# A change to a kernel

A Trainium2 kernel in raw Bass. Each change is traced through the code before it is run; then its result is given, and at the end why.

## The inputs

From the reference program:

~~~python
D_MODEL = 2048
BATCH = 1
SEQ = 256
DEPTH = 1
EPS = 1e-6
DA_HEADS = 8
DA_QK_DIM = 64
DA_V_DIM = 2 * DA_QK_DIM
ROPE_DIM = DA_QK_DIM // 4
ROPE_THETA = 500000.0
Q_BLOCK = 128
HG_HEADS = 8
HG_K_DIM = 128
HG_V_DIM = 128
HG_CHUNK = 64
DA_QK_W = DA_HEADS * 2 * DA_QK_DIM
DA_V_W = DA_HEADS * DA_V_DIM
HG_K_W = HG_HEADS * HG_K_DIM
HG_V_W = HG_HEADS * HG_V_DIM
SPLIT_SIZES = (DA_QK_W, DA_QK_W, DA_V_W, HG_K_W, HG_K_W, HG_K_W, HG_V_W, HG_V_W, D_MODEL, D_MODEL)
IN_W = sum(SPLIT_SIZES)
SPLIT_IDX = tuple(int(i) for i in np.cumsum(SPLIT_SIZES)[:-1])
PEER_HEADS = 8
PEER_N_KEYS = 128
PEER_N_EXPERTS = PEER_N_KEYS * PEER_N_KEYS
PEER_KEY_DIM = 256
PEER_HALF = PEER_KEY_DIM // 2
PEER_TOPK = 16
PEER_TOKEN_BLOCK = 128
kernel_name = "cond_hybrid_diffattn_hgrn2_peer_encoder"
_drawn_inputs = setup_inputs
def setup_inputs(seed: int = 0) -> dict:
    key = jax.random.key(seed)
    ks = jax.random.split(key, 26)
    f32 = jnp.float32
    nrm = lambda k, shape, s: jax.random.normal(k, shape, f32) * s
    gain = lambda k, shape: 1.0 + 0.02 * jax.random.normal(k, shape, f32)
    L, D = DEPTH, D_MODEL
    return {
        "x": nrm(ks[0], (BATCH, SEQ, D), 1.0),
        "c": nrm(ks[1], (BATCH, D), 1.0),
        "positions": jnp.broadcast_to(jnp.arange(SEQ, dtype=jnp.int32), (BATCH, SEQ)),
        "w_ada": nrm(ks[2], (L, D, 6 * D), 0.5 * D ** -0.5),
        "b_ada": nrm(ks[3], (L, 6 * D), 0.01),
        "norm1_g": gain(ks[4], (L, D)),
        "w_in": nrm(ks[5], (L, D, IN_W), D ** -0.5),
        "diff_lq1": nrm(ks[6], (L, DA_QK_DIM), 0.1),
        "diff_lk1": nrm(ks[7], (L, DA_QK_DIM), 0.1),
        "diff_lq2": nrm(ks[8], (L, DA_QK_DIM), 0.1),
        "diff_lk2": nrm(ks[9], (L, DA_QK_DIM), 0.1),
        "diff_subln_g": gain(ks[10], (L, DA_V_DIM)),
        "hgrn_lb_fwd": nrm(ks[11], (L + 1, HG_K_W), 0.1),
        "hgrn_lb_bwd": nrm(ks[12], (L + 1, HG_K_W), 0.1),
        "hgrn_norm_g": gain(ks[13], (L, HG_V_DIM)),
        "w_branch_attn": nrm(ks[14], (L, DA_V_W, D), DA_V_W ** -0.5),
        "w_branch_hgrn": nrm(ks[15], (L, HG_V_W, D), HG_V_W ** -0.5),
        "w_out": nrm(ks[16], (L, D, D), D ** -0.5),
        "norm2_g": gain(ks[17], (L, D)),
        "peer_wq": nrm(ks[18], (L, D, PEER_HEADS * PEER_KEY_DIM), D ** -0.5),
        "peer_keys1": nrm(ks[19], (L, PEER_HEADS, PEER_N_KEYS, PEER_HALF), PEER_HALF ** -0.5),
        "peer_keys2": nrm(ks[20], (L, PEER_HEADS, PEER_N_KEYS, PEER_HALF), PEER_HALF ** -0.5),
        "peer_u": nrm(ks[21], (L, PEER_N_EXPERTS, D), D ** -0.5),
        "peer_v": nrm(ks[22], (L, PEER_N_EXPERTS, D), PEER_HEADS ** -0.5),
        "final_norm_g": gain(ks[23], (D,)),
    }
def setup_inputs(seed=0):
    import zlib
    import numpy as np
    out = dict(_drawn_inputs(seed))
    spreads = {}
    factors = {'b_ada': 5.29,
     'norm1_g': 8.0,
     'diff_lq1': 64.0,
     'diff_lk1': 64.0,
     'diff_lq2': 6.32,
     'diff_lk2': 64.0,
     'diff_subln_g': 64.0,
     'hgrn_lb_fwd': 8.0,
     'hgrn_lb_bwd': 8.0,
     'hgrn_norm_g': 21.405,
     'norm2_g': 51.49,
     'final_norm_g': 8.188}
    for name, (base, spread) in spreads.items():
        noise = np.random.default_rng([zlib.crc32(name.encode()), seed]).standard_normal(out[name].shape)
        drawn = base * np.exp(spread * noise) if base else spread * noise
        out[name] = __import__('jax').numpy.asarray(drawn.astype(out[name].dtype))
    for name, factor in factors.items():
        out[name] = (out[name] * factor).astype(out[name].dtype)
    return out
~~~

## The kernel

This version passes the check below. Parts that the changes do not touch are left out, as marked.

~~~python
from contextlib import ExitStack
import concourse.bass as bass
import numpy as np
from concourse import mybir
F32 = mybir.dt.float32
F32R = mybir.dt.float32r
I32 = mybir.dt.int32
U32 = mybir.dt.uint32
ACT = mybir.ActivationFunctionType
ALU = mybir.AluOpType
AX = mybir.AxisListType.X
P = 128
D = 2048
T = 256
KT = D // P
TT = T // P
EPS = 1e-6
NQ = 4
KQ = KT // NQ
HEADS = 8
L = 64
# ... lines 22 to 26 left out
ROPE = 16
FRONT_C0 = 0
# ... lines 29 to 36 stand in the diff
C_W = 642
def layer(nc, a, x1_keep, s_keep, out):
# ... lines 39 to 49 left out
    def S(name):
        if name not in sems:
            sems[name] = ctx.enter_context(nc.semaphore(name))
        return sems[name]
    with ctx:
# ... lines 55 to 58 left out
        hhi = place("hhi", [P, KT, T], F32R)
        hlo = place("hlo", [P, KT, T], F32R)
        ones = place("ones", [P, P])
        ident = place("ident", [P, P])
        iota = place("iota", [P, P])
        ada = place("ada", [P, 6, KT])
        bada = place("bada", [P, 6, KT])
        gains = place("gains", [P, 3, KT])
        a1 = place("a1", [P, KT])
        a2 = place("a2", [P, KT])
        cs = place("cs", [P, KT])
# ... lines 70 to 72 left out
        ssq = place("ssq", [P, T])
        rstd = place("rstd", [P, T])
# ... lines 75 to 77 left out
        xT = place("xT", [P, KT, T])
        acc = place("acc", [P, 3, D])
# ... lines 80 to 111 left out
        qk = place("qk", [P, 2, T])
# ... lines 113 to 121 left out
        sq = place("sq", [P, 2, T])
        hr = place("hr", [P, 2, KQ, T])
        top[0] = after_sg - 4 * KT * 2 * T
        xsq = place("xsq", [P, KT, T])
# ... lines 126 to 151 left out
        hr2 = place("hr2", [P, 2, KQ, T])
# ... lines 153 to 158 left out
        G = place("G", [P, T, P], at=gate_at)
# ... lines 160 to 168 left out
        ps = [ctx.enter_context(nc.psum_tensor(f"ps{i}", [P, 512], F32)) for i in range(8)]
# ... lines 170 to 175 left out
        split = S("split")
        pe_read = S("pe_read")
        def load(sp, c0, per, i, pos, halves):
            for half in range(2):
                sp.wait_ge(split, c0 + 0 + 3 * c0 + 4 * per * i + 4 * pos + 2 * half + 2)
                sp.dma_start(raw[:, pos % 2, 2 * half:2 * half + 2, :], halves[half])\
                  .then_inc(raw_full[2 * (pos % 2) + half], 16)
        def landed(eng, c0, per, i, pos, half):
            eng.wait_ge(raw_full[2 * (pos % 2) + half], 16 * (c0 // 2 + pos // 2 + 1) + 16 * (per // 2) * i)
        def hi(act, c0, per, i, pos, w, q):
            if q % 2 == 0:
                landed(act, c0, per, i, pos, q // 2)
            act.wait_ge(pe_read, 4 * w + q + 1)
            act.activation(whi[:, q, :], raw[:, pos % 2, q, :], ACT.Copy).then_inc(hi_ready, 1)
        def lo(dve, pos, w, q):
# ... lines 191 to 200 stand in the diff
        def multiply(pe, c, q, out_ps, xh, xl, kt0=0, first=True, last=True):
            pe.wait_ge(split, 4 * c + q + 9)
            for k in range(KQ):
                w = slice(k * P, (k + 1) * P)
                begin, end = first and k == 0, last and k == KQ - 1
                pe.matmul(out_ps, wlo[:, q, w], xh[:, kt0 + k, :], start=begin, stop=False)
                pe.matmul(out_ps, whi[:, q, w], xl[:, kt0 + k, :], start=False, stop=False)
                mm = pe.matmul(out_ps, whi[:, q, w], xh[:, kt0 + k, :], start=False, stop=end)
            mm.then_inc(pe_read, 1)
# ... lines 210 to 218 left out
        def loop(eng, n, body):
            body(0, True)
            with eng.Fori(1, n) as i:
                body(i, False)
        w_halves = lambda t, i: [t[bass.ds(i, 1), :, 1024 * h:1024 * h + 1024].rearrange("a p n -> (a p) n") for h in range(2)]
        ada_rows = a["w_ada"].rearrange("(k p) n -> k p n", p=P)
        ada_halves = lambda k, s: [ada_rows[bass.ds(k, 1), :, s * D + 1024 * h:s * D + 1024 * h + 1024]
# ... lines 226 to 228 left out
        HQ, FF, FB, HI, DQ, DK, DV, HG = range(8)
        def main_pos(j):
            return 3 * (j // 2) + 2 * (j % 2)
# ... lines 232 to 249 stand in the diff
                    w1, st1 = HEAD_W[2 * j + 1]
                    load(sp, MAIN_C0, MAIN_K, h, 3 * j, w_halves(a["w_in"], st0 * h + w0))
                    load(sp, MAIN_C0, MAIN_K, h, 3 * j + 1, ada_halves(2 * h + j % 2, 2 + j // 2))
                    load(sp, MAIN_C0, MAIN_K, h, 3 * j + 2, w_halves(a["w_in"], st1 * h + w1))
# ... lines 254 to 268 stand in the diff
                for j in range(ROUTE_K):
                    load(sp, U_C0, ROUTE_K, i, j, w_halves(a["u"], ROUTE_K * i + j))
# ... lines 271 to 292 left out
            for g in range(NQ):
                sp.wait_ge(S("y_ready"), g + 1)
                sp.dma_start(out[:, KQ * T * g:KQ * T * (g + 1)],
                             x1[:, KQ * g:KQ * (g + 1), :].rearrange("p k t -> p (k t)")).then_inc(S("stored"), 16)
            sp.wait_ge(S("stored"), 16 * NQ)
        @block.gpsimd
        def _(pool):
# ... lines 300 to 307 stand in the diff
                for d in range(2):
                    for half in range(2):
                        v = atm[half * L:half * L + L, d, :, :]
                        sgn = 1 if d == 0 else -1
# ... lines 312 to 327 stand in the diff
                    pool.wait_ge(S("idf_made"), i + 1)
# ... lines 329 to 332 left out
        def _(act):
# ... lines 334 to 358 left out
            def evac(h, j, dst):
                multiplied(act, 12 * h + j)
                act.activation(dst, ps[j % 2][:, 0:T], ACT.Copy).then_inc(S("evac"), 1)
            def gate_evac(h, j):
                n = j - 8
                evac(h, j, sg[:, bass.ds(2 * h + n // 2, 1), n % 2, :].rearrange("p a t -> p (a t)"))
# ... lines 365 to 380 stand in the diff
                if not first:
# ... lines 382 to 385 left out
                act.activation(hq[:, :], ps[0][:, 0:T], ACT.Copy).then_inc(S("evac"), 1)
# ... lines 387 to 391 left out
                act.activation(fE[:, 0, :], ps[1][:, 0:T], ACT.Sigmoid).then_inc(S("evac"), 1)
                split_hi(3)
                multiplied(act, 12 * h + FB)
                act.activation(fE[:, 1, :], ps[0][:, 0:T], ACT.Sigmoid).then_inc(S("evac"), 1)
                split_hi(4, (0, 1))
                act.wait_ge(S("f_ready"), h + 1)
# ... lines 398 to 421 stand in the diff
                act.wait_ge(S("v_turned"), h + 1)
# ... lines 423 to 431 left out
                for t in range(TT):
                    for m in range(2):
                        n = 2 * t + m
                        act.activation(pr[:, t, m, :], sc_ps[m][:, t * T:(t + 1) * T], ACT.Exp, bias=sm[:, n:n + 1],
# ... lines 436 to 447 stand in the diff
                                   accum_out=sm[:, 18 + t:19 + t]).then_inc(S("ao_sq"), 1)
# ... lines 449 to 455 stand in the diff
            sigmoids(HEADS - 1)
            attention_hi(HEADS - 1)
            hgrn_hi(HEADS - 1)
            def y_hi(n_done, slot, n):
                act.wait_ge(S("y_ready_raw"), n_done)
                act.activation(at(hhi, n), yv[:, slot, :], ACT.Copy).then_inc(S("y_hi"), 1)
            def branch(i, first):
                for j in range(2):
                    for q in range(NQ):
                        hi(act, BR_C0, 2, i, j, BR_W0 + 2 * i + j, q)
                    if j == 1:
                        y_hi(2 * i + 1, 0, 2 * i)
# ... lines 468 to 488 stand in the diff
                multiplied(act, n_w)
                act.wait_ge(S("sc_done"), n_scores)
                act.activation(qp[:, j, :], ps[j][:, 0:T], ACT.Copy).then_inc(S("qp_ready"), 1)
            def copy_scores(n):
# ... lines 493 to 513 stand in the diff
                slot = (j - 1) % 2
# ... lines 515 to 517 left out
                act.wait_ge(S(f"s_kept{slot}"), 16 * pair + 16)
                act.activation(sgel[:, slot, :], ps[slot][:, 0:T], ACT.Gelu).then_inc(S("s_gelu"), 1)
                return n, slot
            def keep(n, slot):
                act.wait_ge(S("s_gelu"), n + 3)
                dst = s_keep[n] if isinstance(n, int) else s_keep[bass.ds(n, 1)].rearrange("a p t -> (a p) t")
# ... lines 524 to 589 left out
        def _(pe):
            def column_sums(s, col, bank, n):
                for k in range(KT):
                    mm = pe.matmul(ps[bank][:, 16 * n + k:16 * n + k + 1], acc[:, col, k * P:(k + 1) * P], ones[:, 0:1],
                                   start=True, stop=True)
                mm.then_inc(S("ada_sums"), 1)
            pe.sem_inc(pe_read, 4)
            pe.wait_ge(S("ones_set"), 2)
            pe.wait_ge(S("xsq"), 1)
# ... lines 599 to 607 stand in the diff
            def outputs_back(h):
# ... lines 609 to 614 left out
            def head(h, first):
                w = 12 * h
                def chunk(j, qs=range(4)):
                    c = MAIN_C0 + MAIN_K * h + main_pos(j)
                    if 0 in qs:
                        pe.wait_ge(S("evac"), w + j + 1)
                    for q in qs:
                        if first and j == 0:
                            pe.wait_ge(S("h1_lo"), q + 1)
                        multiply(pe, c, q, ps[j % 2][:, 0:T], hhi, hlo, kt0=KQ * q, first=q == 0, last=q == 3)
# ... lines 625 to 632 left out
                for j in range(1, 5):
                    chunk(j)
# ... lines 635 to 641 stand in the diff
                        n = 2 * t + d
                        mm = pe.transpose(ps[2][:, n * P:(n + 1) * P], fL[:, d, t * P:(t + 1) * P], ident[:, :])
                mm.then_inc(S("ku_turned"), 1)
                for d in range(2):
                    for c in range(NC):
                        t, half = c // 2, (c % 2) * L
                        for s in range(2):
                            s0 = c * L + s * L // 2
                            lo_t, hi_t = (s * L // 2, L) if d == 0 else (0, (s + 1) * L // 2)
                            mm = pe.matmul(ps[3][half + s * L // 2:half + (s + 1) * L // 2,
                                                 d * P + t * L + lo_t:d * P + t * L + hi_t],
# ... lines 653 to 659 stand in the diff
                pe.matmul(ps[7][:, :], perm[:, :], qk[:, :, :].rearrange("p a n -> p (a n)"), start=True, stop=True)\
# ... lines 661 to 663 left out
                for d in range(2):
                    for n in range(3):
                        c = n if d == 0 else NC - 1 - n
                        t, half = c // 2, (c % 2) * L
# ... lines 668 to 690 left out
                for t in range(TT):
                    for m in range(2):
                        mm = pe.matmul(sc_ps[m][:, t * T:(t + 1) * T], qk[m * 64:m * 64 + 64, 0, t * P:(t + 1) * P],
# ... lines 694 to 708 stand in the diff
                    for k in range(TT):
# ... lines 710 to 722 stand in the diff
                for j in range(2):
                    pe.wait_ge(S("z_read"), 2 * i + j + 1)
                    for q in range(NQ):
# ... lines 726 to 741 stand in the diff
                pe.wait_ge(S("sc_kept"), n + 1)
                for t in range(TT):
                    for m in range(2):
                        key = keys[:, m, bass.ds(n, 1), :].rearrange("p a n -> p (a n)")
                        mm = pe.matmul(ps[2][:, (2 * t + m) * P:(2 * t + m + 1) * P], qp[:, m, t * P:(t + 1) * P], key,
                                       start=True, stop=True, skip_group_check=True)
# ... lines 748 to 763 stand in the diff
                n = at0 + per * i + j
# ... lines 765 to 816 left out
        def _(dve):
# ... lines 818 to 824 left out
            dve.tensor_scalar(ce[:, :], ce[:, :], 1.0, None, ALU.add).then_inc(S("cs_step"), 1)
            dve.wait_ge(S("cs_step"), 1)
# ... lines 827 to 839 stand in the diff
# ... lines 840 to 856 left out
            dve.tensor_tensor(lb[:, :, :], lbs[:, :, :], lbt[:, :, 0, :], ALU.subtract).then_inc(S("lb_step"), 1)
            dve.wait_ge(S("lb_step"), 6)
            dve.tensor_scalar(lbm[:, :, :], lb[:, :, :], -1.0, 1.0, ALU.mult, ALU.add).then_inc(S("lb_step"), 1)
            dve.wait_ge(S("lam_exp"), 1)
# ... lines 861 to 867 stand in the diff
# ... lines 868 to 885 left out
            ang_step(dve.tensor_tensor(ang[:, :], ang[:, :], ropc[:, :], ALU.add))
# ... lines 887 to 902 stand in the diff
                   .then_inc(S("ada_read"), 1)
            def gain(name, dst, scale, which):
# ... lines 905 to 911 stand in the diff
            dve.wait_ge(S("h1_gain"), 2)
# ... lines 913 to 919 stand in the diff
# ... lines 920 to 936 left out
            def head(h, first):
                def chunk(j, qs=range(4)):
                    for q in qs:
                        if first and j == 0:
                            if q >= 2:
                                dve.wait_ge(S("h1_lo"), q - 1)
                            for k in range(KQ):
                                n = KQ * q + k
                                dve.tensor_scalar(hr[:, q % 2, k, :], xsq[:, n, :], a1[:, n:n + 1], ada[:, 0, n:n + 1],
                                                  ALU.mult, ALU.add).then_inc(S("h1_made"), 1)
                            dve.wait_ge(S("h1_made"), KQ * q + KQ)
                            dve.wait_ge(S("h1_hi"), KQ * q + KQ)
# ... lines 949 to 955 stand in the diff
                                      cs[:, bass.ds(2 * h + n % 2, 1)])
# ... lines 957 to 969 left out
                dve.wait_ge(S("evac"), 12 * h + FB + 3)
                for d in range(2):
                    dve.tensor_scalar(fF[:, d, :], fE[:, d, :], lbm[:, d, bass.ds(h, 1)], lb[:, d, bass.ds(h, 1)],
# ... lines 973 to 979 stand in the diff
                dve.tensor_tensor_scan(fE[:, 1, ::-1], scanm[:, :], fF[:, 1, ::-1], 0.0, ALU.mult, ALU.add)\
                   .then_inc(S("scanned"), 1)
                dve.wait_ge(S("scanned"), 2 * h + 2)
                for d in range(2):
# ... lines 984 to 987 left out
                    dve.tensor_tensor(fM[:, d, :].rearrange("p (c l) -> p c l", l=L), b, wide(b[:, :, mid:mid + 1]),
# ... lines 989 to 996 stand in the diff
# ... lines 997 to 999 left out
                for d in range(2):
# ... lines 1001 to 1010 stand in the diff
# ... lines 1011 to 1013 left out
                dve.tensor_tensor(qk[:, :, :], qk[:, :, :], tab(ropc), ALU.mult).then_inc(S("rope_chain"), 1)
# ... lines 1015 to 1046 left out
                for t in range(TT):
                    dve.wait_ge(S("p1_scaled"), 2 * h + t + 1)
                    dve.scalar_tensor_tensor(out=pr[:, t, 0, :], in0=pr[:, t, 0, :], scalar=sm[:, 8 + 2 * t:9 + 2 * t],
                                             in1=pr[:, t, 1, :], op0=ALU.mult, op1=ALU.add).then_inc(S("p_ready"), 1)
                chunk(10)
                chunk(11)
            loop(dve, HEADS, head)
# ... lines 1054 to 1062 stand in the diff
                g = sg[:, bass.ds(n, 1), :, :].rearrange("p a b t -> p (a b t)")
                m = bm[:, slot, :, :].rearrange("p b t -> p (b t)")
                dve.tensor_tensor(m, ps[slot][:, :], g, ALU.mult).then_inc(S("z_read"), 1)
                dve.wait_ge(S("z_read"), count + 2)
                dve.tensor_tensor(yv[:, slot, :], bm[:, slot, 0, :], bm[:, slot, 1, :], ALU.add)\
                   .then_inc(S("y_ready_raw"), 1)
            def y_low(slot, n, count):
                dve.wait_ge(S("y_hi"), count)
                dve.tensor_tensor(at(hlo, n), yv[:, slot, :], at(hhi, n).bitcast(F32), ALU.subtract).then_inc(S("y_lo"), 1)
            def branch(i, first):
                for j in range(2):
# ... lines 1074 to 1079 left out
                    if not (first and j == 0):
                        y_raw(BR_W0 + n, 1 - j, n, n + 1)
# ... lines 1082 to 1125 stand in the diff
            def route(n, k):
# ... lines 1127 to 1269 left out
    half = ROPE // 2
# ... lines 1271 to 1280 left out
def kernel(**inputs):
# ... lines 1282 to 1312 left out
    s_keep = nc.dram_tensor("s_keep", (NKEYS, P, T), F32, kind="Internal").ap()
# ... lines 1314 to 1318 left out
~~~

## The check

Each version is built for the chip and then run in the instruction-level simulator with its race detector on. The run must end, and the outputs must be finite and agree with the reference within bounds. A version can fail by a data race, a semaphore race, a deadlock, NaN or inf, wrong values, a read of memory that it has not written, or a refusal by the build. The simulator fills memory that was never written with NaN and refuses most reads of bytes that still belong to an earlier tile.

## Change 1, to the kernel above

~~~diff
--- before.py
+++ after.py
@@ -29,8 +29,8 @@
 MAIN_C0, MAIN_W0, MAIN_K = 32, 0, 18
 BR_C0, BR_W0 = MAIN_C0 + 8 * MAIN_K, 96
 WO_C0, WO_W0 = BR_C0 + 16, 112
-WQ_C0, WQ_W0 = WO_C0 + 32, 128
-U_C0, U_W0 = WQ_C0 + 16, 144
+WQ_C0, WQ_W0 = WO_C0 + 24, 128
+U_C0, U_W0 = WQ_C0 + 24, 144
 ROUTE_K, GATE_AT, REST_AT = 6, 48, 112
 V_C0, V_W0 = U_C0 + 128, 272
 C_ID, C_PERM, C_IOTA, C_SCAN, C_INV, C_SGN = 0, 128, 256, 384, 640, 641
@@ -191,10 +191,10 @@
             dve.wait_ge(hi_ready, 4 * w + q + 1)
             dve.tensor_tensor(wlo[:, q, :], raw[:, pos % 2, q, :], whi[:, q, :].bitcast(F32), ALU.subtract)\
                .then_inc(split, 1)
-        def ada_chunk(dve, c0, per, i, pos, dst, scalar):
+        def ada_chunk(dve, c0, per, i, pos, dst, scalar, since=2):
             for half in range(2):
                 landed(dve, c0, per, i, pos, half)
-                dve.wait_ge(split, 4 * c0 + 4 * per * i + 4 * pos + 2 * half + 2)
+                dve.wait_ge(split, 4 * c0 + 4 * per * i + 4 * pos + 2 * half + (10 - 4 * since))
                 d = dst[:, 1024 * half:1024 * half + 1024]
                 dve.scalar_tensor_tensor(out=d, in0=raw[:, pos % 2, 2 * half:2 * half + 2, :].rearrange("p a n -> p (a n)"),
                                          scalar=scalar, in1=d, op0=ALU.mult, op1=ALU.add).then_inc(split, 2)
@@ -232,18 +232,20 @@
         block = ctx.enter_context(nc.Block())
         @block.sync
         def _(sp):
-            def front(i):
-                for s in range(2):
-                    load(sp, FRONT_C0, 2, i, s, ada_halves(i, s))
+            def front(s, i):
+                for j in range(2):
+                    load(sp, FRONT_C0 + KT * s, 2, i, j, ada_halves(2 * i + j, s))
             sp.dma_start(cs[:, :], a["cT"]).then_inc(S("ld_c"), 16)
             with sp.Fori(0, 2) as i:
-                front(i)
+                front(0, i)
             for t, n in ((bada, "b_ada"), (gains, "gains"), (ident, "ident"), (iota, "iota"), (perm, "perm"),
                          (scanm, "scanm"), (posi, "posi"), (invs, "inv"), (lqk, "lqk"), (vnorm, "vnorm"), (lbt, "lbt")):
                 sp.dma_start(t[:], a[n]).then_inc(S("ld_small"), 16)
             sp.dma_start(xT[:, :, :], a["xT"]).then_inc(S("ld_x"), 16)
-            with sp.Fori(2, 16) as i:
-                front(i)
+            with sp.Fori(2, 8) as i:
+                front(0, i)
+            with sp.Fori(0, 8) as i:
+                front(1, i)
             with sp.Fori(0, 8) as h:
                 for j in range(6):
                     w0, st0 = HEAD_W[2 * j]
@@ -254,15 +256,16 @@
             with sp.Fori(0, 8) as i:
                 for j in range(2):
                     load(sp, BR_C0, 2, i, j, w_halves(a["w_br"], 2 * i + j))
-            with sp.Fori(0, 8) as i:
-                for j in range(2):
-                    load(sp, WO_C0, 4, i, 2 * j, w_halves(a["w_out"], 2 * i + j))
-                    load(sp, WO_C0, 4, i, 2 * j + 1, ada_halves(2 * i + j, 5))
+            def with_gate2(c0, weights, k0):
+                with sp.Fori(0, 4) as i:
+                    for j in range(4):
+                        load(sp, c0, 6, i, main_pos(j), w_halves(a[weights], 4 * i + j))
+                        if j % 2 == 0:
+                            load(sp, c0, 6, i, main_pos(j) + 1, ada_halves(2 * i + (k0 + j // 2), 5))
+            with_gate2(WO_C0, "w_out", 0)
             sp.wait_ge(pe_read, 4 * WO_W0 + 4)
             sp.dma_start(keys[:], a["keys"]).then_inc(S("ld_keys"), 16)
-            with sp.Fori(0, 8) as i:
-                for j in range(2):
-                    load(sp, WQ_C0, 2, i, j, w_halves(a["wq"], 2 * i + j))
+            with_gate2(WQ_C0, "wq", 8)
             sp.wait_ge(S("x1_ready"), KT + 2)
             sp.dma_start(x1_keep, xT[:, :, :].rearrange("p k t -> p (k t)")).then_inc(S("x1_kept"), 16)
             with sp.Fori(0, HEADS) as i:
@@ -300,8 +303,10 @@
             pool.memset(ones[:, :], 1.0).then_inc(S("ones_set"), 1)
             pool.memset(eps[:, :], EPS).then_inc(S("ones_set"), 1)
             pool.memset(acc[:, 0:2, :], 0.0).then_inc(S("acc_zero"), 1)
-            pool.wait_ge(S("ada_sums"), 2)
-            pool.memset(acc[:, :, :], 0.0).then_inc(S("acc_zero"), 1)
+            pool.memset(acc[:, 2, :], 0.0).then_inc(S("acc_zero"), 1)
+            for n in range(2):
+                pool.wait_ge(S("ada_sums"), n + 1)
+                pool.memset(acc[:, n, :], 0.0).then_inc(S("acc_zero"), 1)
             with pool.Fori(0, 8) as h:
                 pool.wait_ge(S("at_copied"), h + 1)
                 apart(pool)
@@ -312,16 +317,17 @@
                         pool.affine_select(out=v, in_=v, compare_op=ALU.is_ge, fill=0.0, base=0,
                                            pattern=[[0, TT], [sgn, L]], channel_multiplier=-sgn)\
                             .then_inc(S("at_masked"), 1)
-            pool.wait_ge(S("ada_sums"), 5)
+            pool.wait_ge(S("ada_sums"), 3)
             pool.memset(acc[:, 0, :], 0.0).then_inc(S("acc_zero"), 1)
             pool.memset(ssq[:, :], 0.0).then_inc(S("ssq_added"), 1)
             def add_sq(i, j):
                 pool.wait_ge(S("sq_ready"), 2 * i + j + 1)
                 pool.wait_ge(S("ssq_added"), 2 * i + j + 1)
                 pool.tensor_tensor(ssq[:, :], ssq[:, :], sq[:, j, :], ALU.add).then_inc(S("ssq_added"), 1)
-            with pool.Fori(0, 8) as i:
+            with pool.Fori(0, 7) as i:
                 add_sq(i, 0)
                 add_sq(i, 1)
+            add_sq(7, 0)
             with pool.Fori(0, 8) as i:
                 for t in range(TT):
                     o = oneh[:, t, :, :].rearrange("p s (k j) -> p s k j", j=TOPK)
@@ -365,16 +371,15 @@
             def head(h, first):
                 def split_hi(j, qs=range(4)):
                     for q in qs:
-                        if first and j == 0:
-                            for n in range(KQ * q, KQ * q + KQ):
-                                act.activation(hhi[:, n, :], xsq[:, n, :], ACT.Identity, scale=a1[:, n:n + 1],
-                                               bias=ada[:, 0, n:n + 1]).then_inc(S("h1_hi"), 1)
                         hi(act, MAIN_C0, MAIN_K, h, main_pos(j), 12 * h + j, q)
+                split_hi(0)
                 if first:
                     act.wait_ge(S("h1_gain"), 2)
                     act.wait_ge(S("x_normed"), 4)
-                split_hi(0)
-                if not first:
+                    for n in range(KT):
+                        act.activation(hhi[:, n, :], xsq[:, n, :], ACT.Identity, scale=a1[:, n:n + 1],
+                                       bias=ada[:, 0, n:n + 1]).then_inc(S("h1_hi"), 1)
+                else:
                     gate_evac(h - 1, 11)
                     sigmoids(h - 1)
                 split_hi(1, (0, 1))
@@ -398,24 +403,25 @@
                 act.activation(fF[:, :, :], fF[:, :, :], ACT.Ln).then_inc(S("logf"), 1)
                 split_hi(4, (2, 3))
                 evac(h, HI, vt[:, :])
+                split_hi(5, (0, 1))
                 act.wait_ge(S("b_diff"), 4 * h + 4)
                 act.activation(fF[:, :, :], fM[:, :, :], ACT.Exp).then_inc(S("e_q"), 1)
                 act.wait_ge(S("e_q"), h + 1)
                 act.activation(fM[:, :, :], fM[:, :, :], ACT.Exp, scale=-1.0).then_inc(S("e_k"), 1)
+                split_hi(5, (2,))
                 act.activation(fL[:, :, :], fL[:, :, :], ACT.Exp).then_inc(S("e_u"), 1)
                 act.activation(fE[:, :, :], fE[:, :, :], ACT.Exp).then_inc(S("e_b"), 1)
-                split_hi(5)
+                split_hi(5, (3,))
                 evac(h, DQ, qk[:, 0, :])
                 act.wait_ge(S("hi_turned"), h + 1)
                 act.activation(hv[:, :, :].rearrange("p a n -> p (a n)"), ps[7][:, 0:T], ACT.Copy).then_inc(S("hv_ready"), 1)
-                split_hi(6, (0, 1))
+                split_hi(6)
+                evac(h, DK, qk[:, 1, :])
                 act.wait_ge(S("ku_turned"), h + 1)
                 act.activation(kun.rearrange("p a b n -> p (a b n)"), ps[2][:, :], ACT.Copy).then_inc(S("kun_ready"), 1)
                 act.wait_ge(S("at_done"), h + 1)
                 act.activation(atm[:, :, :, :].rearrange("p a b n -> p (a b n)"), ps[3][:, 0:256], ACT.Copy)\
                    .then_inc(S("at_copied"), 1)
-                split_hi(6, (2, 3))
-                evac(h, DK, qk[:, 1, :])
                 split_hi(7)
                 evac(h, DV, vt[:, :])
                 split_hi(8, (0, 1))
@@ -436,12 +442,11 @@
                                        scale=0.125, accum_out=sm[:, 4 + n:5 + n]).then_inc(S("p_exp"), 1)
                 split_hi(9, (2, 3))
                 gate_evac(h, 8)
-                split_hi(10, (0, 1, 2))
+                split_hi(10)
                 act.wait_ge(S("p_turned"), h + 1)
                 act.activation(pT[:, :, :].rearrange("p a n -> p (a n)"), ps[2][:, :], ACT.Copy).then_inc(S("pT_ready"), 1)
-                split_hi(10, (3,))
                 gate_evac(h, 9)
-                split_hi(11, (0, 1, 2))
+                split_hi(11)
                 act.wait_ge(S("ao_done"), h + 1)
                 for t in range(TT):
                     act.activation(oan[:, t, :], ps[6][:, T + t * P:T + (t + 1) * P], ACT.Square,
@@ -449,7 +454,6 @@
                 act.wait_ge(S("ao_sq"), 2 * h + 2)
                 act.activation(sm[:, 20:24], sm[:, 16:20], ACT.Sqrt, bias=eps[:, 0:1], scale=1.0 / P)\
                    .then_inc(S("o_root"), 1)
-                split_hi(11, (3,))
                 gate_evac(h, 10)
             loop(act, HEADS, head)
             gate_evac(HEADS - 1, 11)
@@ -468,21 +472,23 @@
                     elif not first:
                         y_hi(2 * i, 1, 2 * i - 1)
             loop(act, 8, branch)
-            y_hi(16, 1, KT - 1)
-            def x1_sq(n_done, slot, n):
+            def x1_sq(n_done, slot, n, n_added):
                 act.wait_ge(S("x1_ready"), n_done + 2)
-                act.wait_ge(S("ssq_added"), n_done)
+                act.wait_ge(S("ssq_added"), n_added)
                 act.activation(sq[:, slot, :], at(xT, n), ACT.Square).then_inc(S("sq_ready"), 1)
             def w_out(i, first):
-                for j in range(2):
-                    for q in range(NQ):
-                        hi(act, WO_C0, 4, i, 2 * j, WO_W0 + 2 * i + j, q)
-                    if j == 1:
-                        x1_sq(2 * i + 1, 0, 2 * i)
-                    elif not first:
-                        x1_sq(2 * i, 1, 2 * i - 1)
-            loop(act, 8, w_out)
-            x1_sq(16, 1, KT - 1)
+                for j in range(4):
+                    for q in range(NQ):
+                        if first and j == 0 and q == 3:
+                            y_hi(16, 1, KT - 1)
+                        hi(act, WO_C0, 6, i, main_pos(j), WO_W0 + 4 * i + j, q)
+                    if not (first and j == 0):
+                        x1_sq(4 * i + j, (j - 1) % 2, 4 * i + j - 1, 4 * i + j)
+            loop(act, 4, w_out)
+            for q in range(NQ):
+                if q == 3:
+                    x1_sq(16, 1, KT - 1, KT - 1)
+                hi(act, WQ_C0, 6, 0, 0, WQ_W0, q)
             act.wait_ge(S("x1_ss"), 1)
             act.activation(rstd[:, :], ps[2][:, 0:T], ACT.Sqrt, bias=eps[:, 0:1], scale=1.0 / D).then_inc(S("x1_root"), 1)
             def copy_query(n_w, j, n_scores):
@@ -493,21 +499,23 @@
                 act.wait_ge(S("sc_done"), n + 2)
                 act.activation(at3(scall, n), ps[2][:, :], ACT.Copy).then_inc(S("sc_kept"), 1)
             def query(i, first):
-                for q in range(NQ):
-                    if first:
-                        for n in range(KQ * q, KQ * q + KQ):
-                            act.wait_ge(S("h2_normed"), n + 1)
-                            act.activation(hhi[:, n, :], hr2[:, (n // KQ) % 2, n % KQ, :], ACT.Identity,
-                                           bias=ada[:, 3, n:n + 1]).then_inc(S("h2_hi"), 1)
-                    hi(act, WQ_C0, 2, i, 0, WQ_W0 + 2 * i, q)
-                if not first:
-                    copy_query(WQ_W0 + 2 * i - 1, 1, i)
-                for q in range(NQ):
-                    hi(act, WQ_C0, 2, i, 1, WQ_W0 + 2 * i + 1, q)
-                    if not first and q == 1:
-                        copy_scores(i - 1)
-                copy_query(WQ_W0 + 2 * i, 0, i + 1)
-            loop(act, 8, query)
+                for g in range(2):
+                    n = 2 * i + g
+                    if not (first and g == 0):
+                        for q in range(NQ):
+                            hi(act, WQ_C0, 6, i, 3 * g, WQ_W0 + 2 * n, q)
+                        copy_query(WQ_W0 + 2 * n - 1, 1, n)
+                    for q in range(NQ):
+                        hi(act, WQ_C0, 6, i, 3 * g + 2, WQ_W0 + 2 * n + 1, q)
+                        if not (first and g == 0) and q == 1:
+                            copy_scores(n - 1)
+                    copy_query(WQ_W0 + 2 * n, 0, n + 1)
+            act.wait_ge(S("ada_read"), 5)
+            for n in range(KT):
+                act.wait_ge(S("h2_normed"), n + 1)
+                act.activation(hhi[:, n, :], hr2[:, (n // KQ) % 2, n % KQ, :], ACT.Identity,
+                               bias=ada[:, 3, n:n + 1]).then_inc(S("h2_hi"), 1)
+            loop(act, 4, query)
             copy_query(WQ_W0 + 15, 1, 8)
             copy_scores(7)
             def gelu(at0, per, i, j):
@@ -599,9 +607,9 @@
             for k in range(KT):
                 mm = pe.matmul(ps[0][:, 0:T], ones[:, :], xsq[:, k, :], start=(k == 0), stop=(k == KT - 1))
             mm.then_inc(S("xss"), 1)
-            pe.wait_ge(split, 4 * MAIN_C0 + 8)
-            column_sums(0, 0, 1, 0)
-            column_sums(1, 1, 1, 1)
+            for n in range(2):
+                pe.wait_ge(split, 4 * KT * (n + 1) + 8)
+                column_sums(n, n, 1, n)
             pe.wait_ge(S("x_root"), 1)
             pe.wait_ge(S("ada_read"), 2)
             pe.wait_ge(S("at_zero"), 1)
@@ -635,7 +643,7 @@
                 pe.wait_ge(S("evac"), w + HI + 3)
                 pe.wait_ge(S("obv_ready"), h + 1)
                 turn_values("hi_turned")
-                chunk(5, (0, 1))
+                chunk(5)
                 pe.wait_ge(S("hg_fac"), 5 * h + 5)
                 for d in range(2):
                     for t in range(TT):
@@ -653,7 +661,6 @@
                                            fM[:, d, s0:s0 + L // 2], fF[:, d, c * L + lo_t:c * L + hi_t],
                                            start=True, stop=True, skip_group_check=True)
                 mm.then_inc(S("at_done"), 1)
-                chunk(5, (2, 3))
                 chunk(6, (0, 1))
                 pe.wait_ge(S("evac"), w + DK + 3)
                 pe.wait_ge(S("hv_ready"), h + 1)
@@ -694,15 +701,14 @@
                                        qk[m * 64:m * 64 + 64, 1, :], start=True, stop=True, skip_group_check=True)
                 mm.then_inc(S("scores"), 1)
                 chunk(8)
-                chunk(9, (0, 1))
+                chunk(9)
                 pe.wait_ge(S("p_ready"), 2 * h + 2)
                 for k in range(TT):
                     for t in range(TT):
                         mm = pe.transpose(ps[2][:, k * T + t * P:k * T + (t + 1) * P], pr[:, t, 0, k * P:(k + 1) * P],
                                           ident[:, :])
                 mm.then_inc(S("p_turned"), 1)
-                chunk(9, (2, 3))
-                chunk(10, (0, 1))
+                chunk(10)
                 pe.wait_ge(S("pT_ready"), h + 1)
                 pe.wait_ge(S("ho_sq"), 2 * h + 2)
                 for t in range(TT):
@@ -710,13 +716,12 @@
                         mm = pe.matmul(ps[6][:, T + t * P:T + (t + 1) * P], pT[:, k, t * P:(t + 1) * P], va[:, k, :],
                                        start=(k == 0), stop=(k == TT - 1))
                 mm.then_inc(S("ao_done"), 1)
-                chunk(10, (2, 3))
                 chunk(11)
             loop(pe, HEADS, head)
             outputs_back(HEADS - 1)
             pe.wait_ge(split, 4 * BR_C0 + 8)
-            for n in range(3):
-                column_sums(2 + n, n, 2, n)
+            column_sums(2, 0, 2, 0)
+            column_sums(4, 2, 2, 1)
             pe.wait_ge(S("evac"), 98)
             pe.wait_ge(S("ob_lo"), HEADS)
             with pe.Fori(0, 8) as i:
@@ -726,16 +731,20 @@
                         xh, xl = (oahi, oalo) if q < 2 else (obhi, oblo)
                         multiply(pe, BR_C0 + 2 * i + j, q, ps[j][:, (q // 2) * T:(q // 2 + 1) * T], xh, xl,
                                  kt0=KQ * (q % 2), first=q % 2 == 0, last=q % 2 == 1)
-            pe.wait_ge(S("y_lo"), KT)
-            with pe.Fori(0, 8) as i:
-                for j in range(2):
-                    pe.wait_ge(S("x1_ready"), 2 * i + j + 1)
-                    for q in range(NQ):
-                        multiply(pe, WO_C0 + 4 * i + 2 * j, q, ps[j][:, 0:T], hhi, hlo, kt0=KQ * q, first=q == 0, last=q == 3)
-            pe.wait_ge(S("ssq_added"), KT + 1)
-            pe.matmul(ps[2][:, 0:T], ones[:, :], ssq[:, :], start=True, stop=True).then_inc(S("x1_ss"), 1)
-            pe.wait_ge(split, 4 * WQ_C0 + 8)
-            column_sums(5, 0, 3, 0)
+            def w_out(i, first):
+                for j in range(4):
+                    pe.wait_ge(S("x1_ready"), 4 * i + j + 1)
+                    for q in range(NQ):
+                        if first and j == 0:
+                            pe.wait_ge(S("y_lo"), KQ * q + KQ)
+                        multiply(pe, WO_C0 + 6 * i + main_pos(j), q, ps[j % 2][:, 0:T], hhi, hlo, kt0=KQ * q,
+                                 first=q == 0, last=q == 3)
+            loop(pe, 4, w_out)
+            pe.wait_ge(S("ssq_added"), KT)
+            pe.matmul(ps[2][:, 0:T], ones[:, :], ssq[:, :], start=True, stop=False)
+            pe.wait_ge(S("sq_ready"), KT)
+            pe.matmul(ps[2][:, 0:T], ones[:, :], sq[:, 1, :], start=False, stop=True).then_inc(S("x1_ss"), 1)
+            column_sums(3, 1, 3, 0)
             pe.wait_ge(S("x1_ready"), KT + 2)
             def scores(n):
                 pe.wait_ge(S("qp_ready"), 2 * n + 4)
@@ -748,16 +757,20 @@
                 mm.then_inc(S("sc_done"), 1)
             pe.wait_ge(S("x1_root"), 1)
             def query(i, first):
-                for j in range(2):
-                    pe.wait_ge(S("qp_ready"), 2 * i + j + 1)
+                for j in range(4):
+                    n = 2 * i + j // 2
+                    pe.wait_ge(S("qp_ready"), 4 * i + j + 1)
                     for q in range(NQ):
                         if first and j == 0:
                             pe.wait_ge(S("h2_lo"), KQ * q + KQ)
-                        multiply(pe, WQ_C0 + 2 * i + j, q, ps[j][:, 0:T], hhi, hlo, kt0=KQ * q, first=q == 0, last=q == 3)
-                    if j == 0 and not first:
-                        scores(i - 1)
+                        multiply(pe, WQ_C0 + 6 * i + main_pos(j), q, ps[j % 2][:, 0:T], hhi, hlo, kt0=KQ * q,
+                                 first=q == 0, last=q == 3)
+                    if j % 2 == 0 and not (first and j == 0):
+                        scores(n - 1)
             pe.wait_ge(S("ld_keys"), 16)
-            loop(pe, 8, query)
+            loop(pe, 4, query)
+            pe.wait_ge(split, 4 * U_C0 + 8)
+            column_sums(5, 0, 3, 0)
             scores(7)
             pe.wait_ge(S("qp_ready"), 18)
             def table_u(at0, per, i, j, q):
@@ -827,13 +840,13 @@
             dve.reciprocal(ce[:, :], ce[:, :]).then_inc(S("cs_step"), 1)
             dve.wait_ge(S("cs_step"), 2)
             dve.tensor_tensor(cs[:, :], cs[:, :], ce[:, :], ALU.mult).then_inc(S("cs_step"), 1)
-            def front(n0, n1):
+            def front(s, n0, n1):
                 with dve.Fori(n0, n1) as i:
-                    for s in range(2):
-                        ada_chunk(dve, FRONT_C0, 2, i, s, acc[:, s, :], cs[:, bass.ds(i, 1)])
+                    for j in range(2):
+                        ada_chunk(dve, FRONT_C0 + KT * s, 2, i, j, acc[:, s, :], cs[:, bass.ds(2 * i + j, 1)], since=1)
             dve.wait_ge(S("acc_zero"), 1)
             dve.wait_ge(S("cs_step"), 3)
-            front(0, 4)
+            front(0, 0, 4)
             dve.wait_ge(S("ld_small"), 16 * 11)
             for n in range(2):
                 if n:
@@ -861,7 +874,7 @@
             dve.tensor_scalar(lam[:, 0:1], lam[:, 3:4], lam[:, 2:3], -LAMBDA_INIT, ALU.subtract, ALU.add)\
                .then_inc(S("lam_ready"), 1)
             dve.tensor_scalar(vnorm[:, 0:1], vnorm[:, 0:1], 1.0 - LAMBDA_INIT, None, ALU.mult).then_inc(S("lam_ready"), 1)
-            front(4, 7)
+            front(0, 4, 6)
             n_ang = [0]
             def ang_step(ins):
                 n_ang[0] += 1
@@ -887,16 +900,16 @@
             dve.tensor_scalar(ang[:, :], ang[:, :], pi, -pi, ALU.min, ALU.max).then_inc(S("ang_ready"), 1)
             dve.wait_ge(S("sin_done"), 2)
             dve.tensor_scalar(rops[:, :], rops[:, :], invs[:, 1:2], None, ALU.mult).then_inc(S("rope_tables"), 1)
-            front(7, 9)
+            front(0, 6, 8)
             dve.wait_ge(S("x_root"), 1)
             dve.reciprocal(rstd[:, :], rstd[:, :]).then_inc(S("x_inv"), 1)
             dve.wait_ge(S("x_inv"), 1)
             for g in range(NQ):
                 if g == 2:
-                    front(9, 12)
+                    front(1, 0, 4)
                 dve.tensor_tensor(xsq[:, KQ * g:KQ * g + KQ, :], xT[:, KQ * g:KQ * g + KQ, :],
                                   rstd[:, :].unsqueeze(1).broadcast_to([P, KQ, T]), ALU.mult).then_inc(S("x_normed"), 1)
-            front(12, 16)
+            front(1, 4, 8)
             def read_sums(s, bank, n, total):
                 dve.wait_ge(S("ada_sums"), total)
                 dve.tensor_tensor(ada[:, s, :], ps[bank][:, 16 * n:16 * n + 16], bada[:, s, :], ALU.add)\
@@ -905,7 +918,9 @@
                 dve.tensor_scalar(dst[:, :], ada[:, scale, :], 1.0, None, ALU.add).then_inc(S(name), 1)
                 dve.wait_ge(S(name), 1)
                 dve.tensor_tensor(dst[:, :], dst[:, :], gains[:, which, :], ALU.mult).then_inc(S(name), 1)
-            read_sums(0, 1, 0, 2)
+            read_sums(0, 1, 0, 1)
+            for q in range(NQ):
+                lo(dve, 0, 0, q)
             read_sums(1, 1, 1, 2)
             dve.wait_ge(S("ada_read"), 2)
             gain("h1_gain", a1, 1, 0)
@@ -913,7 +928,6 @@
             dve.wait_ge(S("lb_step"), 7)
             dve.wait_ge(S("lam_ready"), 2)
             dve.wait_ge(S("rope_tables"), 1)
-            dve.wait_ge(S("acc_zero"), 2)
             def norms(h):
                 dve.wait_ge(S("o_root"), h + 1)
                 dve.reciprocal(sm[:, 24:28], sm[:, 20:24]).then_inc(S("o_inv"), 1)
@@ -949,7 +963,10 @@
                             dve.tensor_tensor(hlo[:, KQ * q:KQ * q + KQ, :], hr[:, q % 2, :, :],
                                               hhi[:, KQ * q:KQ * q + KQ, :].bitcast(F32), ALU.subtract)\
                                .then_inc(S("h1_lo"), 1)
-                        lo(dve, main_pos(j), 12 * h + j, q)
+                        else:
+                            lo(dve, main_pos(j), 12 * h + j, q)
+                        if first and j == 0 and q == 3:
+                            dve.wait_ge(S("acc_zero"), 4)
                         if j % 2 == 0 and q == 3:
                             n = j // 2
                             ada_chunk(dve, MAIN_C0, MAIN_K, h, 3 * n + 1, acc[:, n // 2, :],
@@ -973,7 +990,7 @@
                                       ALU.mult, ALU.add).then_inc(S("f_made"), 1)
                 dve.wait_ge(S("f_made"), 2 * h + 2)
                 dve.tensor_scalar(fK[:, :, :], fF[:, :, :], -1.0, 1.0, ALU.mult, ALU.add).then_inc(S("f_ready"), 1)
-                chunk(4, (0, 1))
+                chunk(4)
                 dve.wait_ge(S("logf"), h + 1)
                 dve.tensor_tensor_scan(fE[:, 0, :], scanm[:, :], fF[:, 0, :], 0.0, ALU.mult, ALU.add)\
                    .then_inc(S("scanned"), 1)
@@ -989,8 +1006,7 @@
                                       ALU.subtract).then_inc(S("b_diff"), 1)
                     dve.tensor_tensor(fL[:, d, :].rearrange("p (c l) -> p c l", l=L), wide(b[:, :, end:end + 1]), b,
                                       ALU.subtract).then_inc(S("b_diff"), 1)
-                chunk(4, (2, 3))
-                chunk(5, (0,))
+                chunk(5, (0, 1, 2))
                 q2 = hq[:, :].unsqueeze(1).broadcast_to([P, 2, T])
                 dve.wait_ge(S("e_b"), h + 1)
                 dve.wait_ge(S("q_silu"), h + 1)
@@ -1001,10 +1017,9 @@
                     end = L - 1 if d == 0 else 0
                     dve.tensor_copy(dec[:, d, :], fE[:, d, :].rearrange("p (c l) -> p c l", l=L)[:, :, end:end + 1]
                                     .rearrange("p c l -> p (c l)")).then_inc(S("hg_fac"), 1)
-                chunk(5, (1,))
+                chunk(5, (3,))
                 dve.wait_ge(S("hg_fac"), 5 * h + 5)
                 dve.tensor_tensor(fE[:, :, :], fE[:, :, :], q2, ALU.mult).then_inc(S("qe_ready"), 1)
-                chunk(5, (2, 3))
                 chunk(6)
                 chunk(7, (0, 1))
                 tab = lambda v: v[:, :].unsqueeze(1).broadcast_to([P, 2, T])
@@ -1054,9 +1069,9 @@
             norms(HEADS - 1)
             outputs(HEADS - 1)
             hgrn_lo(HEADS - 1)
-            for n in range(3):
-                read_sums(2 + n, 2, n, 5)
-            dve.wait_ge(S("ada_read"), 5)
+            read_sums(2, 2, 0, 4)
+            read_sums(4, 2, 1, 4)
+            dve.wait_ge(S("ada_read"), 4)
             gain("h2_gain", a2, 4, 1)
             def y_raw(n_w, slot, n, count):
                 multiplied(dve, n_w)
@@ -1082,44 +1097,56 @@
             dve.wait_ge(S("gates_done"), HEADS)
             loop(dve, 8, branch)
             y_low(0, 14, 15)
-            y_raw(BR_W0 + 15, 1, 15, 16)
-            y_low(1, 15, 16)
-            dve.wait_ge(S("acc_zero"), 3)
             def residual(n_w, slot, n):
                 multiplied(dve, n_w)
                 dve.scalar_tensor_tensor(out=at(xT, n), in0=ps[slot][:, 0:T], scalar=ada[:, 2, bass.ds(n, 1)],
                                          in1=at(xT, n), op0=ALU.mult, op1=ALU.add).then_inc(S("x1_ready"), 1)
             def w_out(i, first):
-                for j in range(2):
-                    for q in range(NQ):
-                        lo(dve, 2 * j, WO_W0 + 2 * i + j, q)
+                for j in range(4):
+                    for q in range(NQ):
+                        lo(dve, main_pos(j), WO_W0 + 4 * i + j, q)
+                        if first and j == 0 and q == 1:
+                            y_raw(BR_W0 + 15, 1, 15, 16)
+                        if first and j == 0 and q == 2:
+                            y_low(1, 15, 16)
                     if not (first and j == 0):
-                        residual(WO_W0 + 2 * i + j - 1, 1 - j, 2 * i + j - 1)
-                    ada_chunk(dve, WO_C0, 4, i, 2 * j + 1, acc[:, 0, :], cs[:, bass.ds(2 * i + j, 1)])
-            loop(dve, 8, w_out)
-            residual(WO_W0 + 15, 1, 15)
+                        residual(WO_W0 + 4 * i + j - 1, (j - 1) % 2, 4 * i + j - 1)
+                    if j % 2 == 0:
+                        if first and j == 0:
+                            dve.wait_ge(S("acc_zero"), 5)
+                        ada_chunk(dve, WO_C0, 6, i, main_pos(j) + 1, acc[:, 0, :], cs[:, bass.ds(2 * i + j // 2, 1)])
+            loop(dve, 4, w_out)
+            for q in range(NQ):
+                if q == 3:
+                    residual(WO_W0 + 15, 1, 15)
+                lo(dve, 0, WQ_W0, q)
             dve.wait_ge(S("x1_root"), 1)
             dve.reciprocal(rstd[:, :], rstd[:, :]).then_inc(S("x1_inv"), 1)
             dve.wait_ge(S("x1_inv"), 1)
             dve.wait_ge(S("h2_gain"), 2)
+            for q in range(NQ):
+                tiles = range(KQ * q, KQ * q + KQ)
+                buf = lambda n: hr2[:, (n // KQ) % 2, n % KQ, :]
+                for n in tiles:
+                    if n >= 2 * KQ:
+                        dve.wait_ge(S("h2_lo"), n - 2 * KQ + 1)
+                    dve.scalar_tensor_tensor(out=buf(n), in0=xT[:, n, :], scalar=a2[:, n:n + 1], in1=rstd[:, :],
+                                             op0=ALU.mult, op1=ALU.mult).then_inc(S("h2_normed"), 1)
+                if q == 0:
+                    read_sums(3, 3, 0, 5)
+                for n in tiles:
+                    dve.wait_ge(S("h2_hi"), n + 1)
+                    dve.scalar_tensor_tensor(out=hlo[:, n, :], in0=buf(n), scalar=ada[:, 3, n:n + 1],
+                                             in1=hhi[:, n, :].bitcast(F32), op0=ALU.add, op1=ALU.subtract)\
+                       .then_inc(S("h2_lo"), 1)
             def query(i, first):
-                for j in range(2):
-                    for q in range(NQ):
-                        if first and j == 0:
-                            tiles = range(KQ * q, KQ * q + KQ)
-                            buf = lambda n: hr2[:, (n // KQ) % 2, n % KQ, :]
-                            for n in tiles:
-                                if n >= 2 * KQ:
-                                    dve.wait_ge(S("h2_lo"), n - 2 * KQ + 1)
-                                dve.scalar_tensor_tensor(out=buf(n), in0=xT[:, n, :], scalar=a2[:, n:n + 1], in1=rstd[:, :],
-                                                         op0=ALU.mult, op1=ALU.mult).then_inc(S("h2_normed"), 1)
-                            for n in tiles:
-                                dve.wait_ge(S("h2_hi"), n + 1)
-                                dve.scalar_tensor_tensor(out=hlo[:, n, :], in0=buf(n), scalar=ada[:, 3, n:n + 1],
-                                                         in1=hhi[:, n, :].bitcast(F32), op0=ALU.add, op1=ALU.subtract)\
-                                   .then_inc(S("h2_lo"), 1)
-                        lo(dve, j, WQ_W0 + 2 * i + j, q)
-            loop(dve, 8, query)
+                for j in range(4):
+                    for q in range(NQ):
+                        if not (first and j == 0):
+                            lo(dve, main_pos(j), WQ_W0 + 4 * i + j, q)
+                    if j % 2 == 0:
+                        ada_chunk(dve, WQ_C0, 6, i, main_pos(j) + 1, acc[:, 0, :], cs[:, bass.ds(2 * i + (8 + j // 2), 1)])
+            loop(dve, 4, query)
             read_sums(5, 3, 0, 6)
             pairs = [(t, m) for t in range(TT) for m in range(2)]
             flat = [cand[:, t, :, :].rearrange("p a b -> p (a b)") for t in range(TT)]
~~~

### Trace

1. Hunks in order.
 - Constants: `WO_C0`+24, `WQ_C0`+24; `U_C0` moves or not.
 - `ada_chunk`: new `since`; semaphore `split`.
 - SP: front streams column 0 wholly, then column 1; `with_gate2` mixes w_out and wq with adaLN column 5.
 - Pool: `acc` memsets per column, `acc_zero` 1..5; `add_sq(7, 1)` dropped.
 - ACT: `h1_hi`, head slots of `split_hi`, `y_hi`, `x1_sq`, early WQ `hi`, `query`.
 - PE: `column_sums` split over banks 1, 2, 3; chunks 5, 9, 10 whole; w_out, `x1_ss` in two matmuls, `query`.
 - DVE: front order, `read_sums` order, early `lo`, head chunks, w_out, h2, `query`.

2. Chunk numbering. Old WO+WQ is 32+16 = 48 and new is 24+24 = 48, so `U_C0` is unchanged. `with_gate2` loads positions 0,1,2,3,4,5 per trip: `main_pos(0..3)` = 0,2,3,5 with adaLN at 1 and 4. Four trips of 6 give 24. Rows are `2*i + (k0 + j // 2)`: 0..7 for WO and 8..15 for WQ. DVE takes cs columns `2*i + j//2` and `2*i + (8 + j//2)`, the same rows. Closes.

3. `split` arithmetic. `multiply` waits `4 * c + q + 9`, so the count starts at 8. With `since=1` the wait is 4c+2half+6, which is chunk c-1's same half done. Front now accumulates consecutive chunks into one column, so that is needed and sufficient. With `since=2` the wait is 4c+2half+2; adaLN chunks are three apart in the main, WO and WQ streams, so the earlier add is covered.

4. `acc` zeroing. Increments are: 1 for columns 0:2, 2 for column 2, 3 for column 0 after `ada_sums` 1, 4 for column 1 after `ada_sums` 2, 5 for column 0 after `ada_sums` 3. DVE waits 1 before front, 4 before the first main adaLN chunk, 5 before the first WO adaLN chunk. Does any memset hit a column still being summed? Column 1 is summed by `ada_sums` 2, and column 0 for the second time by `ada_sums` 3. Closes.

5. Front sums on PE: `pe.wait_ge(split, 4 * KT * (n + 1) + 8)` gives 72 for n=0 (chunks 0..15) and 136 for n=1 (chunks 16..31). Then `column_sums(n, n, 1, n)` writes bank 1: columns 0..15 for n=0, columns 16..31 for n=1.
 DVE runs `front(1, 4, 8)`, whose last add brings `split` to 136, and then `read_sums(0, 1, 0, 1)`. That waits only `ada_sums` >= 1 and reads `ps[1][:, 0:16]`.
 Question: can the second column sum write bank 1 during that read? After chunk 31 `split` is 136, so PE is released into `column_sums(1, 1, 1, 1)`. DVE goes straight from chunk 31 to `read_sums(0, ...)`; `ada_sums` reached 1 long before, when 72 was met. PE does not wait on `ada_read` until `pe.wait_ge(S("ada_read"), 2)`, which stands after both sums. DVE does not wait for `ada_sums` 2 until `read_sums(1, 1, 1, 2)`. So a TensorE write and a VectorE read of bank 1, all 128 partitions, are released by the same event, with no edge between them.
 The columns are disjoint, yet the Trainium skill's PSUM page states that a TensorE write and a VectorE read on one bank and quadrant collide even at disjoint columns, raising `PSUM_COLLISION`, and must be guarded by bank. The old call `read_sums(0, 1, 0, 2)` waited for both sums and so held this order. This is a fault.

6. Could something incidental order the pair? The wait on split >= 136 follows only the adds before the read. DVE's later `lo(dve, 0, 0, q)` lies after the read and PE needs it only later, in `multiply`. Nothing orders it.

7. The other sums. `column_sums(2, 0, 2, 0)` and `column_sums(4, 2, 2, 1)` share bank 2, but both readers wait for total 4. `read_sums(3, 3, 0, 5)` is alone in bank 3; `column_sums(5, 0, 3, 0)` comes after PE's `h2_lo` waits, which depend on `h2_hi`, which ACT issues after `ada_read` 5. Closes.

8. Head order. ACT does `split_hi(5, (0, 1))` before `b_diff`, needing PE chunk 4 quarters 0 and 1. DVE `chunk(4)` needs `hi` 4 quarters 2 and 3, which ACT issues just after Ln. ACT `split_hi(10)` needs PE chunk 9, now wholly before `p_ready`; `split_hi(11)` needs chunk 10, now wholly before `ao_done`. No cycle in printed lines; where DVE runs chunk 9 is left out.

9. Branch to w_out. DVE: lo 0, lo 1, `y_raw(15)`, lo 2, `y_low(15)`, lo 3. ACT: hi 0..2, `y_hi(16, ...)`, hi 3. No cycle. Bank 0 is free for tile 0 because `y_raw` of tile 14 waited its own `z_read` before any WO `lo`. Bank 1 is free because tile 0's quarter 3 waits `y_lo` 16.

10. `x1_ss`. Pool adds tiles 0..14, so `ssq_added` ends at 16 = KT. Tile 15 sits in `sq` slot 1, and PE adds it under `sq_ready` 16 with `start=False`. The last `x1_sq` needs 15 adds counted (tiles 0..13), and slot 1 last held tile 13. Sum complete.

11. Query. ACT does WQ chunk 0 `hi` early, DVE its `lo` early, and both skip it in `query`. `copy_query(WQ_W0 + 2 * n - 1, 1, n)` keeps the old numbering with n = 2i+g. `acc[:, 0, :]` now stays live past the query loop. Whether anything is placed over it is in left-out lines.

12. Weighing. The stream and semaphore counts hold. The unordered pair of step 5 is structural and early, ahead of any later placement question. Forecast: a PSUM bank race on `ps[1]` between `column_sums(1, 1, 1, 1)` on PE and `read_sums(0, 1, 0, 1)` on DVE. The remaining doubt is whether the detector works by bank or by bytes, since the bytes are disjoint.

Verdict before the run: it fails with a data race (chance of passing: 22 in 100).

### Result

The version failed with a data race.

~~~text
PsumBankConflict: PSUM bank conflict (core 0): PE WRITE(ps1) and the earlier DVE READ(ps1) both use PSUM bank 1, partitions 0-31, and nothing orders them: the earlier instruction is DVE instruction #102 and engine PE is only synchronized with DVE instructions through #101.
Prior Instruction I-7615 : DVE TensorTensor wait:S[ada_sums]>=1 out=[dt.float32@ada_57_set:[[96, 128], [1, 16]]] in=[dt.float32@ps1_set:[[512, 128], [1, 16]], dt.float32@bada_58_set:[[96, 128], [1, 16]]] op=AluOpType.add  update:S[ada_read]++1
Current Instruction I-3369 :  PE Matmult wait:S[split]>=136 out=[dt.float32@ps1_set+16:[[512, 128], [1, 1]]] in=[dt.float32@ones_54_set:[[128, 128], [1, 1]], dt.float32@acc_71_set+2048:[[6144, 128], [1, 128]]] start_tensor_calc=True stop_tensor_calc=True tile_size=(128, 128) tile_position=(0, 0) 
~~~

## Trying a fix

Step 5 of the trace found it: DVE #102, waiting `ada_sums` >= 1 and updating `ada_read`, is `read_sums(0, 1, 0, 1)`; the PE write at `ps1_set+16`, waiting `split` >= 136, is `column_sums(1, 1, 1, 1)`. PE needs a wait for that read.

~~~diff
--- before.py
+++ after.py
@@ -610,4 +610,6 @@
             for n in range(2):
                 pe.wait_ge(split, 4 * KT * (n + 1) + 8)
+                if n:
+                    pe.wait_ge(S("ada_read"), n)
                 column_sums(n, n, 1, n)
             pe.wait_ge(S("x_root"), 1)
~~~

The second sum now starts only after `ada_read` reaches 1, so the bank 1 read is finished. The read needs only `ada_sums` 1, already given, so no cycle arises; the next `ada_read` increment follows `ada_sums` 2 and hence this wait. Banks 2 and 3 show no similar pair. Remaining risk is a fault hidden behind this early stop, such as left-out placements over the longer-lived `acc` or the reordered heads. Chance of passing: 77 in 100.

The patched version passed the check.

The run confirms that the wait for `ada_read` 1 orders the pair and that no further fault stops this build in the simulator; it was not run on a chip. The patch cures the fault and keeps the split of the sums. It gives up any overlap of the second column sum with the first bank 1 read. A separate bank for that sum is another place to mend. The forecast's risks over left-out placements did not show in the run.

## Why change 1 failed

The deciding rule is the one step 5 takes from the Trainium skill's PSUM page: a TensorE write and a VectorE read in one bank and quadrant conflict even on disjoint columns. Before the change, `read_sums(0, 1, 0, 2)` waited for both sums, so no sum was still being written when the read began. That page gives mostly wrong data on the reader, so a chip overlapping the two would be harmed; no chip run is given.

The trace in hindsight. The forecast was right, by the reported pair. Step 5 decided it; step 6 holds in that no printed edge orders the pair. Step 10 is false in "needs 15 adds counted (tiles 0..13)": `ssq_added` 15 is the `ssq` memset plus 14 adds, and its conclusion stands. The result settles the doubt of step 12: for this PE write and DVE read in PSUM the checker works by bank and partitions, not by bytes. Steps 8 and 11 left points to omitted lines, DVE's chunk 9 and what lies over `acc`; the patched version meets no fault there in its run.

To carry over. When a batch of matmul groups sharing one PSUM bank and a 32-partition quadrant of it is split so that each result is read as soon as its own count arrives, check that the next group's write there waits for the read, even when the columns are disjoint.
